# A change to a kernel

A Trainium2 kernel in Tile for eight cores. Each change is traced through the code before it is run; then its result is given, and at the end why.

## The inputs

From the reference program:

~~~python
D_MODEL = 2048
BATCH = 1
SEQ = 256
DEPTH = 2
GRID_W = 64
CTX_LEN = 256
N_MIXERS = 3
HEAD_DIM = 128
N_HEADS = D_MODEL // HEAD_DIM
N_KV_HEADS = 4
GQA_GROUP = N_HEADS // N_KV_HEADS
Q_BLOCK = 128
ROPE_THETA = 10000.0
D_FF = -(-8 * D_MODEL // (3 * 256)) * 256
HYENA_EMB = 33
HYENA_ORDER = 64
HYENA_FAST_DECAY = 0.3
HYENA_SLOW_DECAY = 1.5
HYENA_TARGET = 1e-2
N_MOD = 6
NORM_EPS = 1e-6
F32 = jnp.float32
kernel_name = 'hybrid_hyena_shortconv_gqa_dit_trunk'
_drawn_inputs = setup_float32
def setup_float32(seed: int = 0) -> dict:
    key = jax.random.key(0)
    n_a = len(range(0, DEPTH, N_MIXERS))
    n_b = len(range(1, DEPTH, N_MIXERS))
    n_c = len(range(2, DEPTH, N_MIXERS))
    keys = iter(jax.random.split(key, 40))
    def nrm(shape, scale):
        return jax.random.normal(next(keys), shape, F32) * scale
    d, f = D_MODEL, D_FF
    qkv_cols = (N_HEADS + 2 * N_KV_HEADS) * HEAD_DIM
    return {
        'x': nrm((BATCH, SEQ, d), 1.0),
        'c': nrm((BATCH, d), 1.0),
        'ctx': nrm((BATCH, CTX_LEN, d), 1.0),
        'c_ctx': nrm((d,), 1.0),
        'norm1_g': 1.0 + nrm((DEPTH, d), 0.02),
        'norm2_g': 1.0 + nrm((DEPTH, d), 0.02),
        'w_mod': nrm((DEPTH, d, N_MOD * d), 0.5 * d ** -0.5),
        'b_mod': nrm((DEPTH, N_MOD * d), 0.02),
        'ffn_w_gate': nrm((DEPTH, d, f), d ** -0.5),
        'ffn_w_up': nrm((DEPTH, d, f), d ** -0.5),
        'ffn_w_down': nrm((DEPTH, f, d), f ** -0.5),
        'hy_w_in': nrm((n_a, d, 3 * d), d ** -0.5),
        'hy_b_in': nrm((n_a, 3 * d), 0.02),
        'hy_short_w': nrm((n_a, 3, 3 * d), 3 ** -0.5),
        'hy_short_b': nrm((n_a, 3 * d), 0.02),
        'hy_f_w1': nrm((n_a, HYENA_EMB, HYENA_ORDER), HYENA_EMB ** -0.5),
        'hy_f_b1': nrm((n_a, HYENA_ORDER), 0.1),
        'hy_f_w2': nrm((n_a, HYENA_ORDER, HYENA_ORDER), HYENA_ORDER ** -0.5),
        'hy_f_b2': nrm((n_a, HYENA_ORDER), 0.1),
        'hy_f_w3': nrm((n_a, HYENA_ORDER, HYENA_ORDER), HYENA_ORDER ** -0.5),
        'hy_f_b3': nrm((n_a, HYENA_ORDER), 0.1),
        'hy_f_w4': nrm((n_a, HYENA_ORDER, 2 * d), 0.01),
        'hy_f_freq': 1.0 + nrm((n_a, HYENA_ORDER), 0.02),
        'hy_skip': nrm((n_a, d), 1.0),
        'hy_w_out': nrm((n_a, d, d), d ** -0.5),
        'hy_b_out': nrm((n_a, d), 0.02),
        'sc_w_in': nrm((n_b, d, 3 * d), d ** -0.5),
        'sc_conv_w': nrm((n_b, 3, d), 3 ** -0.5),
        'sc_w_out': nrm((n_b, d, d), d ** -0.5),
        'at_w_qkv': nrm((n_c, d, qkv_cols), d ** -0.5),
        'at_q_g': 1.0 + nrm((n_c, HEAD_DIM), 0.02),
        'at_k_g': 1.0 + nrm((n_c, HEAD_DIM), 0.02),
        'at_w_o': nrm((n_c, d, d), d ** -0.5),
        'final_g': 1.0 + nrm((d,), 0.02),
    }
def setup_float32(seed=0):
    import zlib
    import numpy as np
    out = dict(_drawn_inputs(seed))
    spreads = {}
    factors = {'norm1_g': 2.882,
     'norm2_g': 6.739,
     'hy_b_in': 3.446,
     'hy_short_b': 3.93,
     'hy_f_b1': 3.921,
     'hy_f_b2': 3.534,
     'hy_f_b3': 2.883,
     'hy_f_freq': 8.0,
     'hy_b_out': 45.847,
     'final_g': 8.09}
    for name, (base, spread) in spreads.items():
        noise = np.random.default_rng([zlib.crc32(name.encode()), seed]).standard_normal(out[name].shape)
        drawn = base * np.exp(spread * noise) if base else spread * noise
        out[name] = jnp.asarray(drawn.astype(out[name].dtype))
    for name, factor in factors.items():
        out[name] = (out[name] * factor).astype(out[name].dtype)
    return out
def setup_inputs():
    return {k: jnp.asarray(v).astype(jnp.bfloat16) for k, v in setup_float32(0).items()}
~~~

## The kernel

This version passes the check below. Parts that the changes do not touch are left out, as marked.

~~~python
import math
import ml_dtypes
import numpy as np
import concourse.bass as bass
import concourse.tile as tile
from concourse import mybir
BF = mybir.dt.bfloat16
F32 = mybir.dt.float32
I32 = mybir.dt.int32
ACT = mybir.ActivationFunctionType
ALU = mybir.AluOpType
AX = mybir.AxisListType
ALL = ("core_a", "core_b", "hbm")
D = 2048
T = 256
FS = 704
EPS = 1e-6
GROUP = [list(range(8))]
V_BMOD, V_N1, V_N2, V_BIN, V_SW, V_SB, V_SKIP, V_BOUT, V_SCW, V_FG = (
    0, 12, 14, 16, 19, 28, 31, 32, 33, 36)
NV = 37
def input_shard_spec():
    return {
        "x": (None, None, ALL),
        "norm1_g": (None, ALL),
        "norm2_g": (None, ALL),
        "ffn_w_gate": (None, None, ALL),
        "ffn_w_up": (None, None, ALL),
        "ffn_w_down": (None, ALL, None),
        "hy_skip": (None, ALL),
        "hy_w_out": (None, None, ALL),
        "hy_b_out": (None, ALL),
        "sc_conv_w": (None, None, ALL),
        "sc_w_out": (None, None, ALL),
        "final_g": (ALL,),
    }
def _consts():
# ... lines 38 to 41 left out
    C = np.cos(ang)
    S = np.sin(ang)
# ... lines 44 to 58 left out
    decay = np.exp(-t * np.abs(deltas)[None, :]).astype(np.float32)
    b = lambda a: np.ascontiguousarray(a).astype(ml_dtypes.bfloat16)
    return dict(fwd=b(fwd), inv=b(inv), zT=np.ascontiguousarray(z.T), decay=b(decay),
                idb=b(np.eye(128)), idf=np.eye(128, dtype=np.float32))
def chunk(t0, n, pieces=None):
    st = n + 2 + (n % 2)
    pieces = pieces or [(t0, n)]
    return dict(t0=t0, n=n, st=st, pieces=pieces, L=2 * st + 2 * len(pieces))
def kernel(tc, ins, outs):
    nc = tc.nc
    with tc.manual_schedule(engines={mybir.EngineType.PE, mybir.EngineType.SP, mybir.EngineType.Pool}):
        _body(tc, nc, ins, outs[0])
def _body(tc, nc, ins, out):
    v_, s_, t_ = nc.vector, nc.scalar, nc.tensor
    cst = {k: nc.inline_tensor(a, name=f"c_{k}") for k, a in _consts().items()}
    pools = []
    def open_pool(cm):
        pools.append(cm)
        return cm.__enter__()
    one = open_pool(tc.sbuf_pool(name="one", bufs=1))
    wk = open_pool(tc.sbuf_pool(name="wk", bufs=2))
    w8p = open_pool(tc.sbuf_pool(name="w8p", bufs=11))
    wgp = open_pool(tc.sbuf_pool(name="wgp", bufs=1))
    pm = open_pool(tc.psum_pool(name="pm", bufs=6))
    px = open_pool(tc.psum_pool(name="px", bufs=2))
    def bank(shape=None, dt=F32):
        return pm.tile(shape or [128, 512], dt, name="mm", tag="mm")
    def misc(shape=None, dt=F32):
        return px.tile(shape or [128, 512], dt, name="ms", tag="ms")
    wdma = []
    def load(dst, src, depth=4):
        i = nc.sync.dma_start(out=dst, in_=src)
        if len(wdma) >= depth:
            tc.add_manual_dep(
                i.ins, wdma[-depth].ins.name,
                mybir.DependencyInfo(mybir.DependencyClass.Sync, mybir.DependencyReason.DATA),
                reason="throttle")
        wdma.append(i)
        return i
    pid = nc.sync.partition_id()
    def cols(ap, k):
        return ap[:, bass.ds(pid * 256 + k * D, 256)] if k is not None else ap[:, bass.ds(pid * 256, 256)]
    c_row = one.tile([16, 128], BF, name="c_row")
    s_.dma_start(out=c_row[:], in_=ins["c"].rearrange("o (k p) -> (o k) p", p=128))
    hA = w8p.tile([128, 4096], BF, name="w8", tag="w8")
    fwd = hA[:, 0:1024].rearrange("p (a f) -> p a f", a=2)
    inv = hA[:, 1024:2048].rearrange("p (a f) -> p a f", a=2)
    s_.dma_start(out=fwd, in_=cst["fwd"].rearrange("(a p) f -> p a f", p=128))
    idb = one.tile([128, 128], BF, name="idb")
    s_.dma_start(out=idb[:], in_=cst["idb"][:, :])
    vr0 = one.tile([16, 256], BF, name="vr0")
    s_.dma_start(out=vr0[V_N1:V_N1 + 2, :], in_=ins["norm1_g"][:, :])
    s_.dma_start(out=vr0[V_N2:V_N2 + 2, :], in_=ins["norm2_g"][:, :])
    hB = w8p.tile([128, 4096], BF, name="w8", tag="w8")
    x_tm = hB[:, 2048:2560].rearrange("p (a c) -> p a c", a=2)
    s_.dma_start(out=x_tm, in_=ins["x"].rearrange("o (t p) c -> p (o t) c", p=128))
    vrow = one.tile([NV - 16, 256], BF, name="vrow")
    def slot():
        return w8p.tile([128, 4096], BF, name="w8", tag="w8")
    wm, w_in, w_out, w_gu, w_dn = {}, {}, {}, {}, {}
    def load_cols(dst, src, k):
        v = dst[:].rearrange("p (kt c) -> p kt c", c=256)
        s2 = src.rearrange("(kt p) c -> p kt c", p=128)
        for h in range(4):
            sl = s2[:, 4 * h:4 * h + 4, :]
            load(v[:, 4 * h:4 * h + 4, :], sl if k is None else sl[:, :, bass.ds(pid * 256 + k * D, 256)])
        return v
    def load_mod(l, k):
        wm[l, k] = load_cols(slot(), ins["w_mod"][l], k)
    def load_in(l, k):
        w_in[l, k] = load_cols(slot(), ins["hy_w_in" if l == 0 else "sc_w_in"][0], k)
    def load_out(l):
        w_out[l] = load_cols(slot(), ins["hy_w_out" if l == 0 else "sc_w_out"][0], None)
    def load_gu(l):
        g = ins["ffn_w_gate"][l].rearrange("(kt p) c -> p kt c", p=128)
        u = ins["ffn_w_up"][l].rearrange("(kt p) c -> p kt c", p=128)
        tl = []
        for gi, (c0, w, step) in enumerate(((0, 320, 4), (320, 384, 4))):
            t = wgp.tile([128, 16, 2 * w], BF, name=f"gu{gi}", tag=f"gu{gi}")
            for h in range(0, 16, step):
                hs = slice(h, h + step)
                load(t[:, hs, 0:w], g[:, hs, c0:c0 + w])
                load(t[:, hs, w:2 * w], u[:, hs, c0:c0 + w])
            tl.append(t)
        w_gu[l] = tl
    def load_dn(l):
        src = ins["ffn_w_down"][l]
        tl = []
        for m in range(3):
            w = slot()[:].rearrange("p (a c) -> p a c", a=2)
            tl.append(w)
            if m == 2:
                v_.memset(w[0:64, 1, :], 0.0)
            for a in range(2):
                kt = 2 * m + a
                if kt < 5:
                    r0 = kt * 128 if kt < 2 else kt * 128 + 64
                    for hh in range(2):
                        cs = slice(hh * 1024, hh * 1024 + 1024)
                        load(w[:, a, cs], src[r0:r0 + 128, cs])
                else:
                    load(w[64:128, a, :], src[256:320, :])
        w_dn[l] = tl
    hC, hD = slot(), slot()
    for w in (hC, hD):
        v_.memset(w[:, 0:2], 0.0)
# ... lines 165 to 170 left out
    KA = hB[:, 0:1024].rearrange("p (a f) -> p a f", a=2)
    KB = hB[:, 1024:2048].rearrange("p (a f) -> p a f", a=2)
# ... lines 173 to 179 left out
    fw1 = one.tile([33, 64], BF, name="fw1")
    g_.dma_start(out=fw1[:], in_=ins["hy_f_w1"][0])
    g_.dma_start(out=zT, in_=cst["zT"][:, :])
    fv_row = one.tile([4, 64], BF, name="fv_row")
    fw23 = one.tile([64, 2, 64], BF, name="fw23")
# ... lines 185 to 188 left out
    idf = one.tile([128, 128], F32, name="idf")
    def vr(i, n):
        return vrow[i - 16:i - 16 + n, :]
    s_.dma_start(out=vr(V_SKIP, 1), in_=ins["hy_skip"][:, :])
    s_.dma_start(out=vr(V_BOUT, 1), in_=ins["hy_b_out"][:, :])
    s_.dma_start(out=vr(V_SCW, 3), in_=ins["sc_conv_w"][0])
    s_.dma_start(out=vr(V_FG, 1), in_=ins["final_g"].rearrange("(o c) -> o c", o=1))
# ... lines 196 to 227 left out
    ones_b = one.tile([128, 1], BF, name="ones_b")
    v_.memset(ones_b[:], 1.0)
    ones_f = one.tile([128, 128], F32, name="ones_f")
    v_.memset(ones_f[:], math.sqrt(D))
    sc = one.tile([128, 16], BF, name="sc")
# ... lines 233 to 235 left out
    xs = one.tile([128, 2, 256], F32, name="xs")
# ... lines 237 to 241 left out
    vc = one.tile([128, 2, NV], F32, name="vc")
    def vcol(idx, j):
        return vc[:, j, idx:idx + 1]
    md = one.tile([128, 2, 12], F32, name="md")
    def mod_mm(l, k):
        w = wm[l, k]
        p = misc()
        for j in range(2):
            for kt in range(16):
                t_.matmul(p[:, j:j + 1], w[:, kt, j * 128:(j + 1) * 128], sc[:, kt:kt + 1],
                          start=kt == 0, stop=kt == 15)
        i = l * 6 + k
        v_.tensor_tensor(md[:, :, i:i + 1], p[:, 0:2].unsqueeze(2), vc[:, :, V_BMOD + i:V_BMOD + i + 1], ALU.add)
    gg = one.tile([128, 2, 4], F32, name="gg")
    def make_g(i, l, k, vbase):
        m = l * 6 + k
        v_.scalar_tensor_tensor(gg[:, :, i:i + 1], md[:, :, m:m + 1], 1.0, vc[:, :, vbase + l:vbase + l + 1],
                                ALU.add, ALU.mult)
    mdc = lambda l, k: [md[:, j, l * 6 + k:l * 6 + k + 1] for j in range(2)]
    ggc = lambda i: [gg[:, j, i:i + 1] for j in range(2)]
    CH_IN = chunk(0, 256, [(0, 128), (128, 128)])
    CH0 = [chunk(0, 129, [(0, 128), (128, 1)]), chunk(129, 127)]
    CH1 = [chunk(0, 128), chunk(128, 128)]
    XL = 272
    buf_a = one.tile([128, 2, 8 * XL], BF, name="buf_a")
    buf_b = one.tile([128, 2, 8 * 260], BF, name="buf_b")
    r_in = buf_a[:].rearrange("p c f -> p (c f)")[:, 0:8 * 520].rearrange("p (r f) -> p r f", r=8)
    buf_c = one.tile([128, 2, 8 * XL], BF, name="buf_c")
    r_sh = one.tile([128, 8, 2], BF, name="r_sh")
    r_ya = [buf_a[:, c, :].rearrange("p (r f) -> p r f", r=8) for c in range(2)]
    r_yc = [buf_c[:, c, :].rearrange("p (r f) -> p r f", r=8) for c in range(2)]
    r_yl = [r_ya, r_yc]
    r_z = [buf_b[:, c, :].rearrange("p (r f) -> p r f", r=8) for c in range(2)]
    def gather(cc, i, dst, src):
        inc = cc.remote_dma_broadcast_einops(dst, src, remote_sem=cc.sems[i], repeat="R p f -> S p R f")
        cc.wait_inc(cc.sems[i], inc, acquire=[dst])
    def scatter(cc, i, dst, src):
        inc = cc.remote_dma_broadcast_einops(dst, src, remote_sem=cc.sems[i], rearrange="R p S f -> S p R f")
        cc.wait_inc(cc.sems[i], inc, acquire=[dst])
    def send_x(x, g, sh, ch):
        n, st, t0, L = ch["n"], ch["st"], ch["t0"], ch["L"]
        snd = wk.tile([128, 530], BF, name="snd", tag="snd")
        sq = wk.tile([128, 2, 256], BF, name="sq", tag="sq")
        v_.memset(snd[:, 0:L].rearrange("p (a b) -> p a b", b=2)[:, st:, :], 0.0)
        for j in range(2):
            v_.memset(snd[:, j * st + n:(j + 1) * st], 0.0)
            if sh is not None:
                v_.tensor_copy(snd[:, j * st + n:j * st + n + 1], sh[j])
        for j in range(2):
            s_.activation(sq[:, j, 0:n], x[:, j, t0:t0 + n], ACT.Square)
            v_.tensor_scalar(snd[:, j * st:j * st + n], x[:, j, t0:t0 + n], g[j], None, ALU.mult)
        return snd, sq
    def send_ss(cc, i, dst, snd, sq, ch, L=None):
        st, t0, L = ch["st"], ch["t0"], L or ch["L"]
        for q, (a, m) in enumerate(ch["pieces"]):
            p = misc()
            for j in range(2):
                t_.matmul(p[0:m, 0:1], sq[:, j, a - t0:a - t0 + m], ones_b[:], start=j == 0, stop=j == 1)
            o = 2 * st + 2 * q
            v_.tensor_copy(snd[0:m, o:o + 2].bitcast(F32), p[0:m, 0:1])
        gather(cc, i, dst[:, :, 0:L].bitcast(F32), snd[:, 0:L].bitcast(F32))
    def rstd(ssv, npc):
        rs = wk.tile([128, 2], F32, name="rs", tag="rs")
        v_.tensor_reduce(rs[:, 0:npc], ssv, AX.X, ALU.add)
        h = wk.tile([128, 2], F32, name="rsh", tag="rsh")
        v_.tensor_scalar(h[:, 0:npc], rs[:, 0:npc], D * EPS, 0.5, ALU.add, ALU.mult)
        y = wk.tile([128, 2], F32, name="rsy", tag="rsy")
        v_.tensor_scalar(y[:, 0:npc].bitcast(I32), h[:, 0:npc].bitcast(I32), -0.5, float(0x5F376908 - (1 << 22)),
                         ALU.mult, ALU.add)
        for cst_ in (1.50087896, 1.50000057):
            for q in range(npc):
                v_.scalar_tensor_tensor(rs[:, q:q + 1], y[:, q:q + 1], h[:, q:q + 1], y[:, q:q + 1], ALU.mult, ALU.mult)
            v_.scalar_tensor_tensor(y[:, 0:npc], rs[:, 0:npc], cst_, y[:, 0:npc], ALU.subtract, ALU.mult)
        return y
    def rstd_prep(dst, ch):
        st, L = ch["st"], ch["L"]
        y = rstd(dst[:, :, 2 * st:L].bitcast(F32).rearrange("p r i -> p i r"), len(ch["pieces"]))
        dgs = []
        for q, (a, m) in enumerate(ch["pieces"]):
            dg = wk.tile([128, 128], F32, name="dg", tag=f"dg{q}")
            v_.tensor_scalar(dg[0:m, 0:m], idf[0:m, 0:m], y[0:m, q:q + 1], None, ALU.mult)
            dgs.append(dg)
        return dgs
    def rstd_rows(dgs, ch):
        n = ch["n"]
        rb = wk.tile([128, 256], F32, name="rb", tag="rb")
        p = misc()
        for q, (a, m) in enumerate(ch["pieces"]):
            o = a - ch["t0"]
            t_.matmul(p[:, o:o + m], ones_f[0:m, :], dgs[q][0:m, 0:m], start=True, stop=True)
        v_.tensor_copy(rb[:, 0:n], p[:, 0:n])
        return rb
    def rhs(dst, ch, kt, extra=0):
        R, j, st = kt // 2, kt % 2, ch["st"]
        return dst[:, R, j * st:j * st + ch["n"] + extra]
    F = {}
    def filt_layer(li):
        if li == 0:
            w1f = one.tile([33, 64], F32, name="w1f")
            v_.tensor_copy(w1f[:], fw1[:])
            w23f = one.tile([64, 2, 64], F32, name="w23f")
            v_.tensor_copy(w23f[:], fw23[:])
            fv = one.tile([64, 4], F32, name="fv")
# ... lines 345 to 353 left out
        arg = wk.tile([128, 256], F32, name="arg", tag="t1")[0:64, :]
        v_.tensor_scalar(arg, p[0:64, 0:256], fv[:, li:li + 1], fv[:, 3:4], ALU.add, ALU.mult)
        kk = wk.tile([128, 256], F32, name="kk", tag="ca")[0:64, :]
# ... lines 357 to 361 left out
        else:
            F["h"] = one.tile([64, 256], BF, name="h_bf")
            s_.activation(F["h"][:], kk, ACT.Sin, scale=-6.283185)
    def filt_time():
        for tt in range(2):
            p = misc()
            t_.matmul(p[:, 0:512], F["h"][:, tt * 128:(tt + 1) * 128], fw4.rearrange("h b c -> h (b c)"),
                      start=True, stop=True)
            v_.tensor_tensor(kf[:, tt, :], p[:, 0:256], decay[:, tt, :], ALU.mult)
            v_.tensor_tensor(kb[:, tt, :], p[:, 256:512], decay[:, tt, :], ALU.mult)
            if tt == 0:
                nc.gpsimd.memset(kb[0:1, 0, :], 0.0)
            s_.activation(nkb[:, tt, :], kb[:, tt, :], ACT.Copy, scale=-1.0)
    def filt_spec(ft):
        p = misc()
        cs, ss = slice(ft * 128, (ft + 1) * 128), slice(256 + ft * 128, 256 + (ft + 1) * 128)
        for o, sl, kk in ((0, cs, kb), (256, ss, nkb)):
# ... lines 379 to 386 left out
        if ft == 0:
# ... lines 388 to 392 left out
            s_.activation(KA[0:1, 0, 256:512], p[0:1, 0:256], ACT.Copy)
    def in_tile(l, dst, ch, k, j, extra):
        p = bank()
        n = ch["n"]
        for kt in range(16):
            t_.matmul(p[:, 0:n + extra], w_in[l, k][:, kt, j * 128:(j + 1) * 128],
                      rhs(dst, ch, kt, extra), start=kt == 0, stop=kt == 15)
        return p
    H = {}
    def hy_evac(p, k, j, rb):
        bias = wk.tile([128, 2], F32, name="hbias", tag=f"hb{k}")
        v_.tensor_tensor(bias[:, 0:1], p[:, 256:257], vcol(V_BIN + k, j), ALU.add)
        hf = wk.tile([128, 258], BF, name="hf", tag=f"hf{k}")
        v_.tensor_scalar(hf[:, 0:258:257], bias[:, 0:1].to_broadcast([128, 2]), -1.0, None, ALU.mult)
        v_.scalar_tensor_tensor(bias[:, 1:2], bias[:, 0:1], wsum[:, j, k:k + 1], vcol(V_SB + k, j), ALU.mult, ALU.add)
        v_.tensor_tensor(hf[:, 1:257], p[:, 0:256], rb[:], ALU.mult)
        return hf, bias
    def hy_conv(hb, k, j):
        hf, bias = hb
        u = H["u"]
        p = bank()
        for tap in range(3):
            t_.matmul(p[:, 0:256], dconv[:, tap * 3 + k, j, :], hf[:, tap:tap + 256], start=tap == 0, stop=tap == 2)
        if k == 1:
            v_.scalar_tensor_tensor(H["vx"][:, j, :], p[:, 0:256], bias[:, 1:2], u[:, 4 + j, :], ALU.add, ALU.mult)
        else:
            s_.activation(u[:, k * 2 + j, :], p[:, 0:256], ACT.Identity, bias=bias[:, 1:2])
    def hy_T(j):
        pt = misc([128, 1024], BF)
        for tt in range(2):
            t_.transpose(pt[:, tt * 128:(tt + 1) * 128], H["vx"][:, j, tt * 128:(tt + 1) * 128], idb[:])
        s_.activation(H["uT"][:, :, j * 128:(j + 1) * 128],
                      pt[:, 0:256].rearrange("p (a b) -> p a b", b=128), ACT.Copy)
    def hy_F(ft):
        M, uT = H["M"], H["uT"]
        p = bank()
        for tt in range(2):
            t_.matmul(p[:, 0:256], fwd[:, tt, ft * 128:(ft + 1) * 128], uT[:, tt, :], start=tt == 0, stop=tt == 1)
        for tt in range(2):
            t_.matmul(p[:, 256:512], fwd[:, tt, 256 + ft * 128:256 + (ft + 1) * 128], uT[:, tt, :],
                      start=tt == 0, stop=tt == 1)
        v_.tensor_tensor(M[:, ft, 0:2, :].rearrange("p a c -> p (a c)"), p[:], KA[:, ft, :], ALU.mult)
        v_.tensor_tensor(M[:, ft, 2:4, :].rearrange("p a c -> p (a c)"), p[:], KB[:, ft, :], ALU.mult)
    def hy_inv(cc, i, c, ch):
        t0, n = ch["t0"], ch["n"]
        M = H["M"]
        z = wk.tile([128, 260], BF, name="z", tag="z")
        for j in range(2):
            p = bank()
            t_.matmul(p[:, 0:n], dskip[:, j, :], H["vx"][:, j, t0:t0 + n], start=True, stop=False)
            for ft in range(2):
                for q in (0, 3, 1, 2):
                    o = (0 if q in (0, 3) else 256) + t0
                    t_.matmul(p[:, 0:n], M[:, ft, q, j * 128:(j + 1) * 128], inv[:, ft, o:o + n],
                              start=False, stop=ft == 1 and q == 2)
            v_.tensor_tensor(z[:, j * n:(j + 1) * n], p[:, 0:n], H["u"][:, j, t0:t0 + n], ALU.mult)
        gather(cc, i, r_z[c][:, :, 0:2 * n], z[:, 0:2 * n])
    def out_j(l, c, ch, j, g):
        n, t0 = ch["n"], ch["t0"]
        p = bank()
        for kt in range(16):
            R, jj = kt // 2, kt % 2
            t_.matmul(p[:, 0:n], w_out[l][:, kt, j * 128:(j + 1) * 128],
                      r_z[c][:, R, jj * n:(jj + 1) * n], start=kt == 0, stop=kt == 15)
        v_.scalar_tensor_tensor(xs[:, j, t0:t0 + n], p[:, 0:n], g[j], xs[:, j, t0:t0 + n], ALU.mult, ALU.add)
    acts = {}
    def gu_begin(c):
        act = wk.tile([128, 6, 130], BF, name="act", tag="act")
        v_.memset(act[0:64, 5, :], 0.0)
        acts[c] = act
    def gu_mm(l, c, ch, i):
        n, dst = ch["n"], r_yl[l][c]
        e = 1 if c == 0 else 0
        p = bank()
        if i == 2:
            t = w_gu[l][0]
            for kt in range(16):
                t_.matmul(p[0:64, 0:n + e], t[:, kt, 256:320], rhs(dst, ch, kt, e), start=kt == 0, stop=kt == 15)
            for kt in range(16):
                t_.matmul(p[64:128, 0:n + e], t[:, kt, 576:640], rhs(dst, ch, kt, e), start=kt == 0, stop=kt == 15)
        else:
            t, o, w = (w_gu[l][0], i * 128, 320) if i < 2 else (w_gu[l][1], (i - 3) * 128, 384)
            for kt in range(16):
                t_.matmul(p[:, 0:n + e], t[:, kt, o:o + 128], rhs(dst, ch, kt, e), start=kt == 0, stop=kt == 15)
            for kt in range(16):
                t_.matmul(p[:, 256:256 + n + e], t[:, kt, w + o:w + o + 128], rhs(dst, ch, kt, e),
                          start=kt == 0, stop=kt == 15)
        return p
    def gu_evac(l, c, ch, i, p, rb, bias):
        n = ch["n"]
        act = acts[c]
        ai = {0: 0, 1: 1, 2: 5, 3: 2, 4: 3, 5: 4}[i]
        if i != 2:
            if c == 0:
                v_.tensor_copy(bias[:, i, :], p[:].rearrange("p (a b) -> p a b", b=256)[:, :, n])
            pg, pu, sl, so = p[:, 0:n], p[:, 256:256 + n], slice(0, 128), slice(0, 128)
            bg, bu = bias[:, i, 0:1], bias[:, i, 1:2]
        else:
            if c == 0:
                v_.tensor_copy(bias[:, i, 0:1], p[:, n:n + 1])
            sl, so = slice(0, 64), slice(64, 128)
            pg, pu = p[sl, 0:n], p[so, 0:n]
            bg, bu = bias[sl, i, 0:1], bias[so, i, 0:1]
        t1 = wk.tile([128, 130], F32, name="f1", tag="f1")
        v_.tensor_tensor(t1[sl, 0:n], pg, rb[sl, 0:n], ALU.mult)
        sg = wk.tile([128, 130], F32, name="f2", tag="f2")
        s_.activation(sg[so, 0:n], t1[sl, 0:n], ACT.Silu, bias=bg)
        t2 = wk.tile([128, 130], F32, name="f3", tag="f3")
        v_.tensor_tensor(t2[so, 0:n], pu, rb[so, 0:n], ALU.mult)
        v_.scalar_tensor_tensor(act[so, ai, 0:n], t2[so, 0:n], bu, sg[so, 0:n], ALU.add, ALU.mult)
    def dn_ch(cc, i, c, ch, mid=None):
        n, act = ch["n"], acts[c]
        snd = wk.tile([128, 2080], BF, name="dsnd", tag="dsnd")[:].rearrange("p (r f) -> p r f", r=8)
        for r in range(8):
            if mid and r in mid:
                mid[r]()
            p = bank()
            for j in range(2):
                for kt in range(6):
                    t_.matmul(p[:, j * n:(j + 1) * n], w_dn[0][kt // 2][:, kt % 2, (2 * r + j) * 128:(2 * r + j + 1) * 128],
                              act[:, kt, 0:n], start=kt == 0, stop=kt == 5)
            if r % 2 == 0:
                s_.activation(snd[:, r, 0:2 * n], p[:, 0:2 * n], ACT.Copy)
            else:
                v_.tensor_copy(snd[:, r, 0:2 * n], p[:, 0:2 * n])
        scatter(cc, i, r_z[c][:, :, 0:2 * n], snd[:, :, 0:2 * n])
    def sum_ch(c, ch, g):
        n, t0 = ch["n"], ch["t0"]
        p = bank()
        for R in range(8):
            t_.matmul(p[:, 0:2 * n], idb[:], r_z[c][:, R, 0:2 * n], start=R == 0, stop=R == 7)
        for j in range(2):
            v_.scalar_tensor_tensor(xs[:, j, t0:t0 + n], p[:, j * n:(j + 1) * n], g[j], xs[:, j, t0:t0 + n],
                                    ALU.mult, ALU.add)
    def dn_tok(cc, i, c, ch, mid=None):
        act = acts[c]
        snd = wk.tile([128, 2080], BF, name="dsnd", tag="dsnd")[:, 0:2048]
        for b in range(4):
            if b == 3 and mid:
                mid()
            p = bank()
            for kt in range(6):
                t_.matmul(p[:], act[:, kt, 0:128], w_dn[1][kt // 2][:, kt % 2, b * 512:(b + 1) * 512],
                          start=kt == 0, stop=kt == 5)
            s_.activation(snd[:, b * 512:b * 512 + 256], p[:, 0:256], ACT.Copy)
            v_.tensor_copy(snd[:, b * 512 + 256:(b + 1) * 512], p[:, 256:512])
        scatter(cc, i, r_z[c][:, :, 0:256], snd.rearrange("p (r f) -> p r f", r=8))
    def sum_tok(cc, i, c, xt, g2r, fgr):
        p = bank()
        for R in range(8):
            t_.matmul(p[:, 0:256], idb[:], r_z[c][:, R, 0:256], start=R == 0, stop=R == 7)
        t1 = wk.tile([128, 256], F32, name="o1", tag="t1")
        v_.tensor_tensor(t1[:], p[:, 0:256], g2r[:], ALU.mult)
        x2 = wk.tile([128, 256], F32, name="o2", tag="ca")
        v_.tensor_tensor(x2[:], t1[:], xt[:, c, :], ALU.add)
        snd = wk.tile([128, 530], BF, name="snd", tag="snd")
        jk = wk.tile([128, 256], F32, name="jk", tag="rb")
        s_.activation(jk[:], x2[:], ACT.Square, accum_out=snd[:, 256:258].bitcast(F32))
        v_.tensor_tensor(snd[:, 0:256], x2[:], fgr[:], ALU.mult)
        return lambda: gather(cc, i, r_ya[c][:, :, 0:258].bitcast(F32), snd[:, 0:258].bitcast(F32))
    def final_tok(c):
        dst = r_ya[c]
        y = rstd(dst[:, :, 256:258].bitcast(F32).rearrange("p r i -> p i r"), 1)
        o = buf_c[:, c, 0:2048]
        ov, sv = o.rearrange("p (r f) -> p r f", r=8), dst[:, :, 0:256]
        na = 0 if c == 0 else 2
        if na:
            s_.activation(ov[:, 8 - na:8, :], sv[:, 8 - na:8, :], ACT.Copy, scale=y[:, 0:1])
        for lo, hi, eng in ((0, 4, nc.sync), (4, 8, nc.scalar)):
            hi2 = min(hi, 8 - na)
            v_.tensor_scalar(ov[:, lo:hi2, :], sv[:, lo:hi2, :], y[:, 0:1], None, ALU.mult)
            eng.dma_start(out=out[0, c * 128:(c + 1) * 128, lo * 256:hi * 256], in_=o[:, lo * 256:hi * 256])
    def short_evac(p, k, j, c, ch, rb, q, gb, bias, xv):
        n, t0 = ch["n"], ch["t0"]
        b = bias[:, 2 * k + j, :]
        if c == 0:
            v_.tensor_copy(b, p[:, n:n + 1])
        t1 = wk.tile([128, 130], F32, name="si", tag="si")
        v_.tensor_tensor(t1[:, 0:n], p[:, 0:n], rb[:, 0:n], ALU.mult)
        if k == 2:
            s_.activation(xv[:, 0:n], t1[:, 0:n], ACT.Identity, bias=b)
        elif k == 1:
            v_.scalar_tensor_tensor(q[:, j, 1 + t0:1 + t0 + n], t1[:, 0:n], b, xv[:, 0:n], ALU.add, ALU.mult)
        else:
            s_.activation(gb[:, j, t0:t0 + n], t1[:, 0:n], ACT.Identity, bias=b)
    def short_zj(z, j, ch, q, gb):
        n, t0 = ch["n"], ch["t0"]
        a = wk.tile([128, 130], F32, name="sa", tag="sa")
        s_.activation(a[:, 0:n], q[:, j, t0:t0 + n], ACT.Copy, scale=vcol(V_SCW, j))
        b = wk.tile([128, 130], F32, name="sb2", tag="sb2")
        v_.scalar_tensor_tensor(b[:, 0:n], q[:, j, t0 + 1:t0 + 1 + n], vcol(V_SCW + 1, j), a[:, 0:n], ALU.mult, ALU.add)
        a2 = wk.tile([128, 130], F32, name="sa2", tag="sa")
        v_.scalar_tensor_tensor(a2[:, 0:n], q[:, j, t0 + 2:t0 + 2 + n], vcol(V_SCW + 2, j), b[:, 0:n], ALU.mult, ALU.add)
        v_.tensor_tensor(z[:, j * n:(j + 1) * n], a2[:, 0:n], gb[:, j, t0:t0 + n], ALU.mult)
    sq_in = wk.tile([128, 2, 256], BF, name="sq", tag="sq")
    s_.activation(sq_in[:], xs[:], ACT.Square)
    def vec_prep():
# ... lines 590 to 599 left out
        for j in range(2):
            nc.gpsimd.tensor_scalar(dskip[:, j, :], idb[:], vcol(V_SKIP, j), None, ALU.mult)
    def warm(k):
        p = misc()
        for _ in range(k):
            t_.matmul(p[:].rearrange("p (a b) -> p a b", a=4), idb[:], idb[:].unsqueeze(1).to_broadcast([128, 4, 128]),
                      start=True, stop=True)
    wsum = one.tile([128, 2, 3], F32, name="wsum")
    dskip = one.tile([128, 2, 128], BF, name="dskip")
    gbo = one.tile([128, 2], F32, name="gbo")
# ... lines 610 to 613 left out
    fb = [one.tile([128, 6, 2], F32, name=f"fb{l}") for l in range(2)]
# ... lines 615 to 620 left out
    with tc.collective(replica_groups=GROUP, sems=7, shared_outs=[buf_a[:], buf_b[:], r_sh[:]]) as cc:
        n, st = 256, CH_IN["st"]
        snd = wk.tile([128, 530], BF, name="snd", tag="snd")
# ... lines 624 to 629 left out
        ssh = wk.tile([128, 2], BF, name="ssh", tag="ssh")
# ... lines 631 to 638 left out
        dgs = rstd_prep(r_in, CH_IN)
# ... lines 640 to 672 left out
        warm(4)
        def outs_and_send(cc, l, CH, i0, gi, g1, sh, fill=None):
            out_j(l, 0, CH[0], 0, g1)
            out_j(l, 0, CH[0], 1, g1)
            s0 = send_x(xs, gi, sh, CH[0])
            if fill:
                warm(4)
                send_ss(cc, i0, r_yl[l][0], *s0, CH[0])
                fill()
                out_j(l, 1, CH[1], 0, g1)
            else:
                out_j(l, 1, CH[1], 0, g1)
                send_ss(cc, i0, r_yl[l][0], *s0, CH[0])
            out_j(l, 1, CH[1], 1, g1)
            s1 = send_x(xs, gi, None, CH[1])
            warm(4)
            send_ss(cc, i0 + 1, r_yl[l][1], *s1, CH[1])
            warm(6)
        rbk = {}
        def gu_phase(l, CH, pairs):
            rbs, pend = rbk.setdefault(l, ([None, None], [[], []]))
            for c, i in pairs:
                if i == 0:
                    pend[c] = [rstd_prep(r_yl[l][c], CH[c])]
                    gu_begin(c)
                p = gu_mm(l, c, CH[c], i)
                if i == 0:
                    pend[c].append(p)
                    continue
                if i == 1:
                    rbs[c] = rstd_rows(pend[c][0], CH[c])
                    gu_evac(l, c, CH[c], 0, pend[c][1], rbs[c], fb[l])
                gu_evac(l, c, CH[c], i, p, rbs[c], fb[l])
        outs_and_send(cc, 0, CH0, 4, ggc(1), mdc(0, 2), mdc(0, 3))
        gu_phase(0, CH0, [(0, 0)])
    with tc.collective(replica_groups=GROUP, sems=8, shared_outs=[buf_b[:], buf_c[:]]) as cc:
        gu_phase(0, CH0, [(0, 1), (1, 0), (1, 1), (0, 2), (1, 2), (0, 3), (0, 4), (0, 5), (1, 3)])
        dn_ch(cc, 0, 0, CH0[0])
        gu_phase(0, CH0, [(1, 4)])
        mod_mm(0, 5)
        gu_phase(0, CH0, [(1, 5)])
        mod_mm(1, 1)
        make_g(2, 1, 1, V_N1)
        x0s = []
        def mid():
            sum_ch(0, CH0[0], mdc(0, 5))
            x0s.append(send_x(xs, ggc(2), mdc(1, 0), CH0[0]))
        def mid2():
            send_ss(cc, 2, r_yc[0], *x0s[0], CH0[0])
        dn_ch(cc, 1, 1, CH0[1], {1: lambda: mod_mm(1, 0), 2: mid, 4: mid2})
        q = one.tile([128, 768], F32, name="q", tag="uq")[:, 0:516].rearrange("p (j n) -> p j n", j=2)
        v_.memset(q[:, :, 0:1], 0.0)
        v_.memset(q[:, :, 257:258], 0.0)
        gb = one.tile([128, 2, 256], F32, name="gb", tag="mgb")
        sbias = one.tile([128, 6, 1], F32, name="sbias")
        def short_chunk(c, hooks):
            ch = CH0[c]
            z = wk.tile([128, 260], BF, name="z", tag="z")
            dgs = rstd_prep(r_yc[c], ch)
            for j in range(2):
                xv = wk.tile([128, 130], F32, name="xv", tag="xv")
                ps = []
                for k in (2, 1, 0):
                    ps.append(in_tile(1, r_yc[c], ch, k, j, 1 - c))
                    if (j, k) in hooks:
                        hooks[j, k]()
                if j == 0:
                    rb = rstd_rows(dgs, ch)
                for k, p in zip((2, 1, 0), ps):
                    short_evac(p, k, j, c, ch, rb, q, gb, sbias, xv)
                short_zj(z, j, CH1[c], q, gb)
            nn = CH1[c]["n"]
            gather(cc, 4 + c, r_z[c][:, :, 0:2 * nn], z[:, 0:2 * nn])
        x1s = []
        def sum_b():
            sum_ch(1, CH0[1], mdc(0, 5))
            x1s.append(send_x(xs, ggc(2), None, CH0[1]))
        def send_b():
            send_ss(cc, 3, r_yc[1], *x1s[0], CH0[1])
        short_chunk(0, {(1, 2): sum_b, (1, 0): send_b})
        mod_mm(1, 2)
        warm(2)
        mod_mm(1, 4)
        make_g(3, 1, 4, V_N2)
        warm(2)
        mod_mm(1, 3)
        warm(2)
        short_chunk(1, {})
        warm(2)
        rows = []
        def gain_rows():
            mod_mm(1, 5)
            warm(2)
            for r, col in ((0, mdc(1, 5)), (1, [vcol(V_FG, j) for j in range(2)])):
                row = one.tile([128, 256], F32, name=f"row{r}")
                p = misc()
                for j in range(2):
                    dg = wk.tile([128, 128], F32, name="dg", tag=f"dg{j}")
                    v_.tensor_scalar(dg[:], idf[:], col[j], None, ALU.mult)
                    t_.matmul(p[:, j * 128:(j + 1) * 128], ones_f[:], dg[:], start=True, stop=True)
                v_.tensor_scalar(row[:], p[:, 0:256], 1.0 / math.sqrt(D) if r == 0 else 1.0, None, ALU.mult)
                rows.append(row)
                warm(2)
        outs_and_send(cc, 1, CH1, 6, ggc(3), mdc(1, 2), mdc(1, 3), gain_rows)
        gu_phase(1, CH1, [(0, 0)])
    with tc.collective(replica_groups=GROUP, sems=4, shared_outs=[buf_a[:], buf_b[:]]) as cc:
        gu_phase(1, CH1, [(0, 1), (1, 0), (1, 1), (0, 2), (1, 2)] + [(c, i) for c in range(2) for i in range(3, 6)])
        xt = one.tile([128, 2, 256], F32, name="xt", tag="uq")
        dn_tok(cc, 0, 0, CH1[0])
        for c in range(2):
            p = misc()
            for j in range(2):
                t_.transpose(p[:, j * 128:(j + 1) * 128], xs[:, j, c * 128:(c + 1) * 128], idf[:])
            v_.tensor_copy(xt[:, c, :], p[:, 0:256])
        fin = []
        dn_tok(cc, 1, 1, CH1[1], lambda: fin.append(sum_tok(cc, 2, 0, xt, *rows)))
        fin[0]()
        warm(8)
        sum_tok(cc, 3, 1, xt, *rows)()
        final_tok(0)
        final_tok(1)
    for cm in reversed(pools):
        cm.__exit__(None, None, None)
~~~

## The check

Each version is built for the chip and then run in the instruction-level simulator with its race detector on. The run must end, and the outputs must be finite and agree with the reference within bounds. A version can fail by a data race, a semaphore race, a deadlock, NaN or inf, wrong values, a read of memory that it has not written, or a refusal by the build. The simulator fills memory that was never written with NaN and refuses most reads of bytes that still belong to an earlier tile. Tile gives a tile its slot at its first write; tiles of one tag take their slots in the order in which the code first writes them, while other ready work may be reordered; a deadlock over slots is found when the kernel is built.

## Change 1, to the kernel above

~~~diff
--- before.py
+++ after.py
@@ -26,7 +26,7 @@
         "norm2_g": (None, ALL),
         "ffn_w_gate": (None, None, ALL),
         "ffn_w_up": (None, None, ALL),
-        "ffn_w_down": (None, ALL, None),
+        "ffn_w_down": (None, None, ALL),
         "hy_skip": (None, ALL),
         "hy_w_out": (None, None, ALL),
         "hy_b_out": (None, ALL),
@@ -77,7 +77,7 @@
         return cm.__enter__()
     one = open_pool(tc.sbuf_pool(name="one", bufs=1))
     wk = open_pool(tc.sbuf_pool(name="wk", bufs=2))
-    w8p = open_pool(tc.sbuf_pool(name="w8p", bufs=11))
+    w8p = open_pool(tc.sbuf_pool(name="w8p", bufs=10))
     wgp = open_pool(tc.sbuf_pool(name="wgp", bufs=1))
     pm = open_pool(tc.psum_pool(name="pm", bufs=6))
     px = open_pool(tc.psum_pool(name="px", bufs=2))
@@ -142,22 +142,20 @@
             tl.append(t)
         w_gu[l] = tl
     def load_dn(l):
-        src = ins["ffn_w_down"][l]
+        src = ins["ffn_w_down"][l].rearrange("(R f) c -> f R c", R=8)
         tl = []
         for m in range(3):
-            w = slot()[:].rearrange("p (a c) -> p a c", a=2)
+            w = slot()[:].rearrange("p (k c) -> p k c", c=256)
             tl.append(w)
-            if m == 2:
-                v_.memset(w[0:64, 1, :], 0.0)
+            if m == 1:
+                v_.memset(w[0:64, 0:8, :], 0.0)
             for a in range(2):
-                kt = 2 * m + a
-                if kt < 5:
-                    r0 = kt * 128 if kt < 2 else kt * 128 + 64
-                    for hh in range(2):
-                        cs = slice(hh * 1024, hh * 1024 + 1024)
-                        load(w[:, a, cs], src[r0:r0 + 128, cs])
+                f0 = (0, 128, 256, 320, 448, 576)[2 * m + a]
+                if f0 == 256:
+                    load(w[64:128, 0:8, :], src[256:320, :, :])
                 else:
-                    load(w[64:128, a, :], src[256:320, :])
+                    for h in range(2):
+                        load(w[:, 8 * a + 4 * h:8 * a + 4 * h + 4, :], src[f0:f0 + 128, 4 * h:4 * h + 4, :])
         w_dn[l] = tl
     hC, hD = slot(), slot()
     for w in (hC, hD):
@@ -264,19 +262,16 @@
     CH1 = [chunk(0, 128), chunk(128, 128)]
     XL = 272
     buf_a = one.tile([128, 2, 8 * XL], BF, name="buf_a")
-    buf_b = one.tile([128, 2, 8 * 260], BF, name="buf_b")
+    buf_b = one.tile([128, 2, 8 * XL], BF, name="buf_b")
+    r_act = [one.tile([128, 8, 774], BF, name=f"ract{c}") for c in range(2)]
     r_in = buf_a[:].rearrange("p c f -> p (c f)")[:, 0:8 * 520].rearrange("p (r f) -> p r f", r=8)
-    buf_c = one.tile([128, 2, 8 * XL], BF, name="buf_c")
     r_sh = one.tile([128, 8, 2], BF, name="r_sh")
     r_ya = [buf_a[:, c, :].rearrange("p (r f) -> p r f", r=8) for c in range(2)]
-    r_yc = [buf_c[:, c, :].rearrange("p (r f) -> p r f", r=8) for c in range(2)]
-    r_yl = [r_ya, r_yc]
-    r_z = [buf_b[:, c, :].rearrange("p (r f) -> p r f", r=8) for c in range(2)]
+    r_yb = [buf_b[:, c, :].rearrange("p (r f) -> p r f", r=8) for c in range(2)]
+    r_yl = [r_ya, r_yb]
+    r_zl = [r_yb, r_act]
     def gather(cc, i, dst, src):
         inc = cc.remote_dma_broadcast_einops(dst, src, remote_sem=cc.sems[i], repeat="R p f -> S p R f")
-        cc.wait_inc(cc.sems[i], inc, acquire=[dst])
-    def scatter(cc, i, dst, src):
-        inc = cc.remote_dma_broadcast_einops(dst, src, remote_sem=cc.sems[i], rearrange="R p S f -> S p R f")
         cc.wait_inc(cc.sems[i], inc, acquire=[dst])
     def send_x(x, g, sh, ch):
         n, st, t0, L = ch["n"], ch["st"], ch["t0"], ch["L"]
@@ -446,19 +441,19 @@
                     t_.matmul(p[:, 0:n], M[:, ft, q, j * 128:(j + 1) * 128], inv[:, ft, o:o + n],
                               start=False, stop=ft == 1 and q == 2)
             v_.tensor_tensor(z[:, j * n:(j + 1) * n], p[:, 0:n], H["u"][:, j, t0:t0 + n], ALU.mult)
-        gather(cc, i, r_z[c][:, :, 0:2 * n], z[:, 0:2 * n])
+        gather(cc, i, r_zl[0][c][:, :, 0:2 * n], z[:, 0:2 * n])
     def out_j(l, c, ch, j, g):
         n, t0 = ch["n"], ch["t0"]
         p = bank()
         for kt in range(16):
             R, jj = kt // 2, kt % 2
             t_.matmul(p[:, 0:n], w_out[l][:, kt, j * 128:(j + 1) * 128],
-                      r_z[c][:, R, jj * n:(jj + 1) * n], start=kt == 0, stop=kt == 15)
+                      r_zl[l][c][:, R, jj * n:(jj + 1) * n], start=kt == 0, stop=kt == 15)
         v_.scalar_tensor_tensor(xs[:, j, t0:t0 + n], p[:, 0:n], g[j], xs[:, j, t0:t0 + n], ALU.mult, ALU.add)
     acts = {}
-    def gu_begin(c):
-        act = wk.tile([128, 6, 130], BF, name="act", tag="act")
-        v_.memset(act[0:64, 5, :], 0.0)
+    def gu_begin(c, n):
+        act = wk.tile([128, 774], BF, name="act", tag="act")
+        v_.memset(act[0:64, 2 * n:3 * n], 0.0)
         acts[c] = act
     def gu_mm(l, c, ch, i):
         n, dst = ch["n"], r_yl[l][c]
@@ -481,7 +476,6 @@
     def gu_evac(l, c, ch, i, p, rb, bias):
         n = ch["n"]
         act = acts[c]
-        ai = {0: 0, 1: 1, 2: 5, 3: 2, 4: 3, 5: 4}[i]
         if i != 2:
             if c == 0:
                 v_.tensor_copy(bias[:, i, :], p[:].rearrange("p (a b) -> p a b", b=256)[:, :, n])
@@ -499,48 +493,37 @@
         s_.activation(sg[so, 0:n], t1[sl, 0:n], ACT.Silu, bias=bg)
         t2 = wk.tile([128, 130], F32, name="f3", tag="f3")
         v_.tensor_tensor(t2[so, 0:n], pu, rb[so, 0:n], ALU.mult)
-        v_.scalar_tensor_tensor(act[so, ai, 0:n], t2[so, 0:n], bu, sg[so, 0:n], ALU.add, ALU.mult)
-    def dn_ch(cc, i, c, ch, mid=None):
-        n, act = ch["n"], acts[c]
-        snd = wk.tile([128, 2080], BF, name="dsnd", tag="dsnd")[:].rearrange("p (r f) -> p r f", r=8)
-        for r in range(8):
-            if mid and r in mid:
-                mid[r]()
-            p = bank()
+        v_.scalar_tensor_tensor(act[so, i * n:(i + 1) * n], t2[so, 0:n], bu, sg[so, 0:n], ALU.add, ALU.mult)
+    def act_send(cc, i, c, ch, g0, g1):
+        n = ch["n"]
+        sl = slice(g0 * n, g1 * n)
+        gather(cc, i, r_act[c][:, :, sl], acts[c][:, sl])
+    def dn_kt(l, t, R):
+        return w_dn[l][t // 2][:, t % 2 * 8 + R, :]
+    def dn_ch(c, ch, g, hook=None):
+        n, t0 = ch["n"], ch["t0"]
+        p = [bank(), bank()]
+        for h in range(2):
             for j in range(2):
-                for kt in range(6):
-                    t_.matmul(p[:, j * n:(j + 1) * n], w_dn[0][kt // 2][:, kt % 2, (2 * r + j) * 128:(2 * r + j + 1) * 128],
-                              act[:, kt, 0:n], start=kt == 0, stop=kt == 5)
-            if r % 2 == 0:
-                s_.activation(snd[:, r, 0:2 * n], p[:, 0:2 * n], ACT.Copy)
-            else:
-                v_.tensor_copy(snd[:, r, 0:2 * n], p[:, 0:2 * n])
-        scatter(cc, i, r_z[c][:, :, 0:2 * n], snd[:, :, 0:2 * n])
-    def sum_ch(c, ch, g):
-        n, t0 = ch["n"], ch["t0"]
+                if h == 1 and j == 0 and hook:
+                    hook()
+                for t in range(3 * h, 3 * h + 3):
+                    for R in range(8):
+                        t_.matmul(p[j][:, 0:n], dn_kt(0, t, R)[:, j * 128:(j + 1) * 128],
+                                  r_act[c][:, R, t * n:(t + 1) * n], start=t + R == 0, stop=t + R == 12)
+        for j in range(2):
+            v_.scalar_tensor_tensor(xs[:, j, t0:t0 + n], p[j][:, 0:n], g[j], xs[:, j, t0:t0 + n], ALU.mult, ALU.add)
+    def dn_tok(c, ch, hook=None):
+        n = ch["n"]
         p = bank()
-        for R in range(8):
-            t_.matmul(p[:, 0:2 * n], idb[:], r_z[c][:, R, 0:2 * n], start=R == 0, stop=R == 7)
-        for j in range(2):
-            v_.scalar_tensor_tensor(xs[:, j, t0:t0 + n], p[:, j * n:(j + 1) * n], g[j], xs[:, j, t0:t0 + n],
-                                    ALU.mult, ALU.add)
-    def dn_tok(cc, i, c, ch, mid=None):
-        act = acts[c]
-        snd = wk.tile([128, 2080], BF, name="dsnd", tag="dsnd")[:, 0:2048]
-        for b in range(4):
-            if b == 3 and mid:
-                mid()
-            p = bank()
-            for kt in range(6):
-                t_.matmul(p[:], act[:, kt, 0:128], w_dn[1][kt // 2][:, kt % 2, b * 512:(b + 1) * 512],
-                          start=kt == 0, stop=kt == 5)
-            s_.activation(snd[:, b * 512:b * 512 + 256], p[:, 0:256], ACT.Copy)
-            v_.tensor_copy(snd[:, b * 512 + 256:(b + 1) * 512], p[:, 256:512])
-        scatter(cc, i, r_z[c][:, :, 0:256], snd.rearrange("p (r f) -> p r f", r=8))
-    def sum_tok(cc, i, c, xt, g2r, fgr):
-        p = bank()
-        for R in range(8):
-            t_.matmul(p[:, 0:256], idb[:], r_z[c][:, R, 0:256], start=R == 0, stop=R == 7)
+        for t in range(6):
+            if t == 3 and hook:
+                hook()
+            for R in range(8):
+                t_.matmul(p[:, 0:256], r_act[c][:, R, t * n:(t + 1) * n], dn_kt(1, t, R), start=t + R == 0,
+                          stop=t + R == 12)
+        return p
+    def res_tok(cc, i, c, p, xt, g2r, fgr):
         t1 = wk.tile([128, 256], F32, name="o1", tag="t1")
         v_.tensor_tensor(t1[:], p[:, 0:256], g2r[:], ALU.mult)
         x2 = wk.tile([128, 256], F32, name="o2", tag="ca")
@@ -549,11 +532,11 @@
         jk = wk.tile([128, 256], F32, name="jk", tag="rb")
         s_.activation(jk[:], x2[:], ACT.Square, accum_out=snd[:, 256:258].bitcast(F32))
         v_.tensor_tensor(snd[:, 0:256], x2[:], fgr[:], ALU.mult)
-        return lambda: gather(cc, i, r_ya[c][:, :, 0:258].bitcast(F32), snd[:, 0:258].bitcast(F32))
+        gather(cc, i, r_act[c][:, :, 0:258].bitcast(F32), snd[:, 0:258].bitcast(F32))
     def final_tok(c):
-        dst = r_ya[c]
+        dst = r_act[c]
         y = rstd(dst[:, :, 256:258].bitcast(F32).rearrange("p r i -> p i r"), 1)
-        o = buf_c[:, c, 0:2048]
+        o = fo[:, c * 2048:(c + 1) * 2048]
         ov, sv = o.rearrange("p (r f) -> p r f", r=8), dst[:, :, 0:256]
         na = 0 if c == 0 else 2
         if na:
@@ -694,7 +677,7 @@
             for c, i in pairs:
                 if i == 0:
                     pend[c] = [rstd_prep(r_yl[l][c], CH[c])]
-                    gu_begin(c)
+                    gu_begin(c, CH[c]["n"])
                 p = gu_mm(l, c, CH[c], i)
                 if i == 0:
                     pend[c].append(p)
@@ -705,21 +688,21 @@
                 gu_evac(l, c, CH[c], i, p, rbs[c], fb[l])
         outs_and_send(cc, 0, CH0, 4, ggc(1), mdc(0, 2), mdc(0, 3))
         gu_phase(0, CH0, [(0, 0)])
-    with tc.collective(replica_groups=GROUP, sems=8, shared_outs=[buf_b[:], buf_c[:]]) as cc:
-        gu_phase(0, CH0, [(0, 1), (1, 0), (1, 1), (0, 2), (1, 2), (0, 3), (0, 4), (0, 5), (1, 3)])
-        dn_ch(cc, 0, 0, CH0[0])
+    with tc.collective(replica_groups=GROUP, sems=8, shared_outs=[buf_b[:], r_act[0][:], r_act[1][:]]) as cc:
+        gu_phase(0, CH0, [(0, 1), (1, 0), (1, 1), (0, 2), (0, 3), (0, 4), (0, 5)])
+        act_send(cc, 0, 0, CH0[0], 0, 6)
+        gu_phase(0, CH0, [(1, 2), (1, 3)])
+        mod_mm(0, 5)
         gu_phase(0, CH0, [(1, 4)])
-        mod_mm(0, 5)
-        gu_phase(0, CH0, [(1, 5)])
         mod_mm(1, 1)
         make_g(2, 1, 1, V_N1)
-        x0s = []
-        def mid():
-            sum_ch(0, CH0[0], mdc(0, 5))
-            x0s.append(send_x(xs, ggc(2), mdc(1, 0), CH0[0]))
-        def mid2():
-            send_ss(cc, 2, r_yc[0], *x0s[0], CH0[0])
-        dn_ch(cc, 1, 1, CH0[1], {1: lambda: mod_mm(1, 0), 2: mid, 4: mid2})
+        gu_phase(0, CH0, [(1, 5)])
+        act_send(cc, 1, 1, CH0[1], 0, 6)
+        mod_mm(1, 0)
+        dn_ch(0, CH0[0], mdc(0, 5))
+        x0 = send_x(xs, ggc(2), mdc(1, 0), CH0[0])
+        dn_ch(1, CH0[1], mdc(0, 5), lambda: send_ss(cc, 2, r_yb[0], *x0, CH0[0]))
+        x1 = send_x(xs, ggc(2), None, CH0[1])
         q = one.tile([128, 768], F32, name="q", tag="uq")[:, 0:516].rearrange("p (j n) -> p j n", j=2)
         v_.memset(q[:, :, 0:1], 0.0)
         v_.memset(q[:, :, 257:258], 0.0)
@@ -728,12 +711,12 @@
         def short_chunk(c, hooks):
             ch = CH0[c]
             z = wk.tile([128, 260], BF, name="z", tag="z")
-            dgs = rstd_prep(r_yc[c], ch)
+            dgs = rstd_prep(r_yb[c], ch)
             for j in range(2):
                 xv = wk.tile([128, 130], F32, name="xv", tag="xv")
                 ps = []
                 for k in (2, 1, 0):
-                    ps.append(in_tile(1, r_yc[c], ch, k, j, 1 - c))
+                    ps.append(in_tile(1, r_yb[c], ch, k, j, 1 - c))
                     if (j, k) in hooks:
                         hooks[j, k]()
                 if j == 0:
@@ -742,14 +725,8 @@
                     short_evac(p, k, j, c, ch, rb, q, gb, sbias, xv)
                 short_zj(z, j, CH1[c], q, gb)
             nn = CH1[c]["n"]
-            gather(cc, 4 + c, r_z[c][:, :, 0:2 * nn], z[:, 0:2 * nn])
-        x1s = []
-        def sum_b():
-            sum_ch(1, CH0[1], mdc(0, 5))
-            x1s.append(send_x(xs, ggc(2), None, CH0[1]))
-        def send_b():
-            send_ss(cc, 3, r_yc[1], *x1s[0], CH0[1])
-        short_chunk(0, {(1, 2): sum_b, (1, 0): send_b})
+            gather(cc, 4 + c, r_zl[1][c][:, :, 0:2 * nn], z[:, 0:2 * nn])
+        short_chunk(0, {(0, 1): lambda: send_ss(cc, 3, r_yb[1], *x1, CH0[1])})
         mod_mm(1, 2)
         warm(2)
         mod_mm(1, 4)
@@ -775,20 +752,23 @@
                 warm(2)
         outs_and_send(cc, 1, CH1, 6, ggc(3), mdc(1, 2), mdc(1, 3), gain_rows)
         gu_phase(1, CH1, [(0, 0)])
-    with tc.collective(replica_groups=GROUP, sems=4, shared_outs=[buf_a[:], buf_b[:]]) as cc:
-        gu_phase(1, CH1, [(0, 1), (1, 0), (1, 1), (0, 2), (1, 2)] + [(c, i) for c in range(2) for i in range(3, 6)])
+    with tc.collective(replica_groups=GROUP, sems=5, shared_outs=[r_act[0][:], r_act[1][:]]) as cc:
+        gu_phase(1, CH1, [(0, 1), (1, 0), (1, 1), (0, 2), (0, 3), (0, 4), (0, 5)])
+        act_send(cc, 0, 0, CH1[0], 0, 6)
+        gu_phase(1, CH1, [(1, 2)])
+        act_send(cc, 1, 1, CH1[1], 0, 3)
+        gu_phase(1, CH1, [(1, 3), (1, 4), (1, 5)])
+        act_send(cc, 2, 1, CH1[1], 3, 6)
         xt = one.tile([128, 2, 256], F32, name="xt", tag="uq")
-        dn_tok(cc, 0, 0, CH1[0])
         for c in range(2):
             p = misc()
             for j in range(2):
                 t_.transpose(p[:, j * 128:(j + 1) * 128], xs[:, j, c * 128:(c + 1) * 128], idf[:])
             v_.tensor_copy(xt[:, c, :], p[:, 0:256])
-        fin = []
-        dn_tok(cc, 1, 1, CH1[1], lambda: fin.append(sum_tok(cc, 2, 0, xt, *rows)))
-        fin[0]()
-        warm(8)
-        sum_tok(cc, 3, 1, xt, *rows)()
+        fo = slot()
+        v_.memset(fo[:, 0:2], 0.0)
+        res_tok(cc, 3, 0, dn_tok(0, CH1[0]), xt, *rows)
+        res_tok(cc, 4, 1, dn_tok(1, CH1[1]), xt, *rows)
         final_tok(0)
         final_tok(1)
     for cm in reversed(pools):
~~~

### Trace

1. Hunks in order.
   - Spec: `ffn_w_down` is sharded on its columns.
   - Pool: `w8p` goes from 11 to 10 slots.
   - `load_dn`: the weights are laid out as (f, R, c).
   - Buffers: `buf_c` goes, `buf_b` widens to 272 per rank, and `r_act[0..1]` of [128, 8, 774] is new. `scatter` is removed.
   - `hy_inv` and `out_j` use `r_zl`.
   - `gu_begin` and `gu_evac`: `act` is flat and `ai` is dropped.
   - New `act_send`, `dn_kt`, `dn_ch` and `dn_tok`. `sum_ch` and `sum_tok` go; `res_tok` is new and gathers into `r_act`.
   - `final_tok` reads `r_act` and writes `fo`.
   - Second collective: shares `buf_b` and `r_act`, with a new order and the z gathers into `r_act`.
   - Third collective: 5 semaphores, shares `r_act` only.

2. Is the new contraction the same sum? The shard is now [5632, 256], and `(R f)` gives 8 × 704. Gate and up columns are sharded by core, so rank R's activation f belongs to row R·704+f. The f0 values 0, 128, 256, 320, 448, 576 match the order of `i`: 0–127, 128–255, 256–319, 320–447, 448–575, 576–703. For i=2, `so` is partitions 64–127 and the weights go to `w[64:128, 0:8, :]` of m=1. Partitions 0–63 are zeroed in both the weights and `act[0:64, 2 * n:3 * n]`. All six groups of `act` are written before the send, so no NaN enters here.

3. Accumulation flags. `start=t + R == 0` holds only for t=0, R=0. `stop=t + R == 12` holds only for t=5, R=7, which is the last trip. In `dn_ch`, j=0 and j=1 use separate `bank()` tiles, so interleaving by h does not let one start clear the other's bits. The hook's matmul uses `misc()`, another bank. Two long-lived banks out of six leave room.

4. Shapes. n=129 gives 6·129 = 774, exactly the `r_act` row; n=127 gives 762; n=128 gives 768. `chunk(0, 129, ...)` has st=132 and L=268, within 272; CH1 has st=130 and L=262. The views of 258 bf16 elements taken as float32 start at 0 and are even. In bounds.

5. Space per partition: `r_act` adds 2·8·774·2 = 24768 and `buf_b` adds 384. `buf_c` removes 8704, a `w8p` slot 8192 and `dsnd` 2·4160 = 8320. The net change is −64 bytes, so space shrinks slightly.

6. Do ten slots deadlock? The order of the load calls is not printed. In the shown consumers, layer 0's down tiles take 3, with mods (0,5), (1,1), (1,0) read before them: six tiles. `fo = slot()` comes after the earlier weights were read, and down tiles of layer 1 hold three slots. The printed lines show no cycle; the hidden order leaves some doubt.

7. `snd` and `sq` have two slots each. x0's send is consumed in the hook of `dn_ch(1, ...)`, and x1 is first written afterwards. x1's send is issued at hook (0,1) of the first short chunk, before that chunk's z is finished. Nothing waits on a later user of the same tag.

8. Remote overwrites, first reuse: may z gather 4 land in a peer's `r_act[0]` while that peer still reads activations? Core A's z needs `r_yb[0]` from every core through semaphore 2. Each core's semaphore-2 data comes from `xs` after its own `dn_ch(0, ...)` evacuated both banks. The receipt therefore proves all those reads are over. For `r_act[1]`, semaphore 3 carries x1, which follows `dn_ch(1, ...)` likewise.

9. Second reuse: `r_yb` is rewritten by semaphores 6 and 7. Core A's send 6 follows `out_j(1, 0, ...)`, which consumed z from all cores under semaphore 4. Each z needs all of that core's `in_tile` reads of `r_yb[0]`. Chunk 1 is ordered by semaphore 5. Layer 0's z in `buf_b` is also past, because activations from all cores are needed first and these follow `out_j(0, ...)` everywhere.

10. Third reuse: layer 1's activations overwrite z in `r_act`. A's `act_send(cc, 0, 0, ...)` needs `r_yb[0]` from all, sent by each core only after `out_j(1, 0, ...)`. For chunk 1, semaphore 7 follows `out_j(1, 1, ...)`. The data dependence orders both.

11. Last reuse: `gather(cc, i, r_act[c][:, :, 0:258].bitcast(F32), ...)` in `res_tok`. Who orders it against the peers' `dn_tok`? On core A, `dn_tok(0, CH1[0])` waits on semaphore 0, meaning all eight activation sends of chunk 0 reached A. The sum is then evacuated and gather 3 goes to every core's `r_act[0]`, columns 0–257 of rank A's row.
   - On core B, `dn_tok(0)` reads `r_act[0][:, R, t * n:(t + 1) * n]`: t=0 covers 0–127, t=1 covers 128–255, t=2 covers 256–383. All three overlap the 258 columns.
   - B's activation send 0 is issued before B's remaining gate/up work and before B's `dn_tok(0)`. Receiving it tells A nothing about B's reads.
   - B's own wait on semaphore 0 orders B's reads after the activations, not before A's later write. Semaphore 3 is waited on only by the receiver in order to read.

12. Could another wait close it? A's PE order puts `act_send` 1 and 2 ahead, but A's chunk-0 down product waits on neither from B, and even those precede B's `dn_tok(0)`. For c=1, gather 4 follows A's `dn_tok(1)`, gated by semaphores 1 and 2, and also in PE order by A's `dn_tok(0)`. None of these shows that B's `dn_tok(1)` is finished. Opening the collective precedes the activation sends, so it cannot cover a second write inside the same block. Before the change, the last gather went into `r_ya` while the reads were of `r_z`, and each was written once in that block. The Trainium skill's architecture page says engines synchronise only through semaphores and warns that unsynchronised access to the same memory is a hazard. No printed semaphore runs from B's reads to A's write.

13. Remaining: `fo` is a fresh slot whose used columns 0–4095 are all written by `final_tok` before the output DMAs. `rb` and `jk` share a tag, and `jk` waits for the old row to be released.

14. Weighing: the arithmetic, shapes and earlier reuses close by data flow. The final gathers into `r_act` have no receiver-to-sender ordering, on every schedule. A race detector should meet that at semaphore 3's gather against a peer's `dn_tok(0)`. The doubts are the unseen load order and an unprinted per-send handshake. Forecast: a data race.

Verdict before the run: it fails with a data race (chance of passing: 25 in 100).

### Result

The version failed with a data race.

~~~text
concourse.bass_interp.WorkerRaceCondition: Worker process crashed during simulation: 1 (exit code 1), 2 (exit code 1), 3 (exit code 1), 4 (exit code 1), 5 (exit code 1), 6 (exit code 1), 7 (exit code 1), 8 (exit code 1)
Worker 1 raised bass_rust.RaceCondition: Multi-core race on ract0_344: prior op issued by core 0, current op issued by core 2 (detected on core 0)
WRITE(ract0_344) without proper synchronization with prior op READ(ract0_344) which is core 0 PE instruction #3892, but this WRITE is only synchronized with core 0 PE instructions through #3627.
Prior Instruction I-5596 :  PE Ldweights in=[dt.bfloat16@ract0_344_set+1548:[[6192, 128], [1, 128]]] tile_size=(128, 128) tile_position=(0, 0)  layer=timed_kernel
Current Instruction I-3161 :  PL RemoteDMABroadcastHostgenTriggerAnt wait:S[Activation_88]>=73 out=[dt.float32@ract0_344_set:[[3096, 128], [387, 8], [1, 129]]] in=[dt.float32@snd_3157_set:[[265, 128], [1, 129]]] contiguous_bytes=516 remote_sem=103 remote_sem_name=collective_2_88 local_sem_update=SyncUpdate(sync_type='semaphore', id=127, ant_name='DMAHOSTGEN0_88', update_mode='sem-add-imm', update_value=16, update_reg=None) src_stride_d=0 src_stride_i=262144 src_stride_j=0 dst_stride_s=1548 dst_stride_i=262144 dst_stride_j=0 dim_i=128 dim_j=1 dst_shared=False cce=0 cce_dtype=0 replica_group_siz [cut]
Prior Instruction Traceback:
File "kernel.py", line 70, in kernel
_body(tc, nc, ins, outs[0])
File "kernel.py", line 770, in _body
res_tok(cc, 3, 0, dn_tok(0, CH1[0]), xt, *rows)
File "kernel.py", line 523, in dn_tok
t_.matmul(p[:, 0:256], r_act[c][:, R, t * n:(t + 1) * n], dn_kt(1, t, R), start=t + R == 0,
~~~

## Trying a fix

Step 11 found it: core 2's `res_tok` gather overwrites core 0's `ract0_344`, synchronized through PE #3627, whereas #3892 in `dn_tok` reads row 2 (+1548 = 2·774). The repair needs a destination whose peer reads are finished: `r_ya`, for both chunks. The current instruction's text is cut.

~~~diff
--- before.py
+++ after.py
@@ -533,7 +533,7 @@
         s_.activation(jk[:], x2[:], ACT.Square, accum_out=snd[:, 256:258].bitcast(F32))
         v_.tensor_tensor(snd[:, 0:256], x2[:], fgr[:], ALU.mult)
-        gather(cc, i, r_act[c][:, :, 0:258].bitcast(F32), snd[:, 0:258].bitcast(F32))
+        gather(cc, i, r_ya[c][:, :, 0:258].bitcast(F32), snd[:, 0:258].bitcast(F32))
     def final_tok(c):
-        dst = r_act[c]
+        dst = r_ya[c]
         y = rstd(dst[:, :, 256:258].bitcast(F32).rearrange("p r i -> p i r"), 1)
         o = fo[:, c * 2048:(c + 1) * 2048]
@@ -753,5 +753,5 @@
         outs_and_send(cc, 1, CH1, 6, ggc(3), mdc(1, 2), mdc(1, 3), gain_rows)
         gu_phase(1, CH1, [(0, 0)])
-    with tc.collective(replica_groups=GROUP, sems=5, shared_outs=[r_act[0][:], r_act[1][:]]) as cc:
+    with tc.collective(replica_groups=GROUP, sems=5, shared_outs=[buf_a[:], r_act[0][:], r_act[1][:]]) as cc:
         gu_phase(1, CH1, [(0, 1), (1, 0), (1, 1), (0, 2), (0, 3), (0, 4), (0, 5)])
         act_send(cc, 0, 0, CH1[0], 0, 6)
~~~

The last reads of `r_ya` are layer 0's gate/up work, which every core finishes before its layer 0 activation sends, so later receipts order both final gathers after it. The 258 columns fit in 272, the five semaphores stay, and no space is added. The earlier reuses of `r_act` and `r_yb` in steps 8 to 10 hold. The remaining risk is a later fault in `final_tok` or in the values, which the race hid; it looks small. Chance of passing: 90 in 100.

The patched version passed the check.

The run confirms that the three changed lines together pass; none was tested alone, and the patched version was not run on a chip. The patch cures the fault for both chunks and keeps the new contraction; it gives up only the reuse of `r_act`. The forecast's "finishes before its layer 0 activation sends" is false for send 0, which precedes chunk 1's products from (1, 2) on; send 1 follows them all.

## Why change 1 failed

The rule: a push may land only after each receiver's last read of the old bytes is known to the sender. A core's activation send leaves before its own `dn_tok`, and the `wait_inc` after the gather holds the receiver's own later accesses to `dst`, not the sender's push. Before the change the gather went into `r_ya`, while the sums were read from `r_z`.

A chip could be harmed too (not run): a core lagging behind the sender would multiply overwritten activations, a hazard that the Trainium skill's architecture page calls real when unsynced.

The trace in hindsight. The forecast before the first run was right, and step 11 decided it.

Step 12 has one false phrase: "A's PE order puts `act_send` 1 and 2 ahead". The sends are Pool instructions; what PE order puts ahead is the gate/up matmuls. The conclusion there stands. Step 2's "All six groups of `act` are written before the send" is false for layer 1's chunk 1: `act_send(cc, 1, 1, CH1[1], 0, 3)` goes out before the code writes groups 3 to 5. Each send carries only written groups, so no NaN enters all the same.

Step 6 rested on the unprinted load order. The patched version keeps ten slots and passes, which settles that doubt, and the race rules out the handshake that step 14 left open as unprinted. The space count of −64 bytes recounts correctly. For c=1 the same order was missing, so a second race there was likely; the patched version removes it through `r_ya[c]`.

To carry over. When a change makes a cross-core push reuse a buffer that the receivers read, look for an order from each receiver's last read of the old data to the push, such as a message sent after that read that reaches the sender first, directly or through other cores; the receiver's earlier contribution to the same sum does not serve.
